# A change to a kernel

A Trainium2 kernel in raw Bass. Each change is traced through the code before it is run; then its result is given, and at the end why.

## The inputs

From the reference program:

~~~python
D_MODEL = 1024
BATCH = 1
SEQ = 1024
DEPTH = 1
DEC_BATCH = 8
DEC_SEQ = 1
PAST_LEN = 8192
PAGE_SIZE = 128
D_MIX = 2 * D_MODEL
SSD_WIDTH = D_MIX // 2
SSD_HEADDIM = 64
SSD_HEADS = SSD_WIDTH // SSD_HEADDIM
SSD_GROUPS = 2
SSD_STATE = 128
CONV_WIDTH = 4
CONV_DIM = SSD_WIDTH + 2 * SSD_GROUPS * SSD_STATE
SSD_CHUNK = 128
GLA_WIDTH = D_MIX - SSD_WIDTH
GLA_HEADS = 4
GLA_DV = GLA_WIDTH // GLA_HEADS
GLA_DK = GLA_DV // 2
GLA_KEY_WIDTH = GLA_HEADS * GLA_DK
GLA_GATE_RANK = 16
GLA_GATE_TAU = 16.0
GLA_CHUNK = 64
IN_SIZES = (SSD_WIDTH, CONV_DIM, SSD_HEADS, GLA_KEY_WIDTH, GLA_KEY_WIDTH, GLA_WIDTH, GLA_WIDTH, GLA_GATE_RANK)
D_IN_PROJ = sum(IN_SIZES)
PEER_HEADS = 8
PEER_NKEYS = 128
PEER_EXPERTS = PEER_NKEYS * PEER_NKEYS
PEER_TOPK = 16
PEER_DQ = 256
PEER_TOKEN_BLOCK = 128
N_MOD = 6
EPS = 1e-6
kernel_name = 'hymba_ssd_gla_peer_adaln_step'
~~~

The reference program's inputs, by name, type and shape:

~~~text
x_prompt: float32 [1, 1024, 1024]
x_sample: float32 [8, 1, 1024]
state_conv: float32 [1, 8, 3, 1536]
state_ssm: float32 [1, 8, 16, 64, 128]
state_gla: float32 [1, 8, 4, 128, 256]
c_prompt: float32 [1, 1024]
c_sample: float32 [8, 1024]
w_mod: float32 [1, 1024, 6144]
b_mod: float32 [1, 6144]
norm_mix: float32 [1, 1024]
norm_ffn: float32 [1, 1024]
w_in: float32 [1, 1024, 5664]
w_conv: float32 [1, 4, 1536]
b_conv: float32 [1, 1536]
dt_bias: float32 [1, 16]
a_log: float32 [1, 16]
d_skip: float32 [1, 16]
ssd_norm: float32 [1, 1024]
w_gate_up: float32 [1, 16, 512]
b_gate: float32 [1, 512]
gla_norm: float32 [1, 256]
w_out: float32 [1, 2048, 1024]
w_query: float32 [1, 1024, 2048]
sub_keys1: float32 [1, 8, 128, 128]
sub_keys2: float32 [1, 8, 128, 128]
expert_down: float32 [1, 16384, 1024]
expert_up: float32 [1, 16384, 1024]
norm_final: float32 [1024]
~~~

## The kernel

This version passes the check below. Parts that the changes do not touch are left out, as marked.

~~~python
from contextlib import ExitStack
import concourse.bass as bass
from concourse import mybir
F32 = mybir.dt.float32
F32R = mybir.dt.float32r
U32 = mybir.dt.uint32
ACT = mybir.ActivationFunctionType
ALU = mybir.AluOpType
AXX = mybir.AxisListType.X
P = 128
D = 1024
KD = D // P
SEQ = 1024
NT = SEQ // P
NS = 8
# ... lines 16 to 18 left out
MODS = 6 * D
NXBC = 12
NQK = 8
HS = 16
HP = 64
GH = 4
GV = 256
HALF = 64
PH = 8
TOPK = 16
SLOTS = PH * TOPK
RING = 8
GROUP = 4
EPS = 1e-6
LOWEST = -3.0e38
def bcast(ap, shape):
    return ap.to_broadcast(shape)
# ... lines 36 to 46 left out
class Chain:
    def __init__(self, eng, sem, base=0):
        self.eng, self.sem, self.base, self.n = eng, sem, base, 0
    def step(self, ins):
        ins.then_inc(self.sem, 1)
        self.n += 1
        self.eng.wait_ge(self.sem, self.base + self.n)
    def step_apart(self, ins):
        ins.then_inc(self.sem, 1)
        self.n += 1
        wait_apart(self.eng, self.sem, self.base + self.n)
    def mark(self, ins):
        ins.then_inc(self.sem, 1)
        self.n += 1
    def join(self):
        self.eng.wait_ge(self.sem, self.base + self.n)
class Prog:
    def __init__(self, nc, stack, io):
        self.nc, self.io = nc, io
# ... lines 66 to 79 left out
        self.ones = s("ones", [P, P])
# ... lines 81 to 91 left out
    def sem(self, name):
        handle = self.nc.alloc_semaphore(name=name)
        self.sems.append(handle)
        return handle
# ... lines 96 to 100 left out
    def bank(self, n, rows=P, cols=512, at=0):
        return self.ps[0:rows, n * 512 + at:n * 512 + at + cols]
def modulation(g, x, r):
    nc, io = g.nc, g.io
    NB = MODS // 512
    with ExitStack() as st:
        sb = lambda n, s: st.enter_context(nc.sbuf_tensor(n, s, F32))
        sem = lambda n: g.sem(n)
        c_sb = sb("c_sb", [NS + 1, D])
        sc_sb = sb("sc_sb", [NS + 1, D])
        cT = sb("cT", [P, KD, NS + 1])
        w = sb("w_mod_sb", [P, 2, KD, 512])
# ... lines 113 to 120 stand in the diff
        silu_done, cT_ps, cT_done = sem("m_silu_done"), sem("m_cT_ps"), sem("m_cT_done")
        prod, summed, stored = sem("m_prod"), sem("m_summed"), sem("m_stored")
        block = st.enter_context(nc.Block())
        @block.sync
        def _(sp):
            sp.dma_start(c_sb[:], io["c_all"]).then_inc(c_in, 16)
# ... lines 127 to 138 stand in the diff
        @block.gpsimd
        def _(pool):
            for t, v in ((g.ident, 0.0), (g.tri, 1.0), (g.later, 1.0), (g.ones, 1.0),
                         (g.sel8, 1.0), (g.eye8, 1.0), (g.eps, EPS)):
                nc.gpsimd.memset(t[:], v).then_inc(consts0, 1)
            nc.gpsimd.iota(g.iota16[:], [[1, TOPK]], base=0, channel_multiplier=0,
# ... lines 145 to 163 left out
        def _(act):
            act.wait_ge(c_in, 16)
            nc.scalar.activation(sc_sb[:], c_sb[:], ACT.Silu).then_inc(silu_done, 1)
            act.wait_ge(cT_ps, 1)
# ... lines 168 to 177 stand in the diff
            act.wait_ge(consts0, 8)
            nc.scalar.activation(lr[:], ms[:], ACT.Ln, scale=1.0 / D, bias=g.eps[:]).then_inc(logged, 1)
            act.wait_ge(logged, 1)
            nc.scalar.activation(r[:], lr[:], ACT.Exp, scale=-0.5).then_inc(r_ready, 1)
            act.wait_ge(r_ready, 1)
        @block.tensor
        def _(pe):
# ... lines 185 to 191 left out
            with pe.Fori(0, NB // 2) as i:
                for b in range(2):
                    pe.wait_ge(w_in[b], i * 16 + 16)
# ... lines 195 to 197 left out
                    last.then_inc(prod, 1)
                pe.wait_ge(summed, i * 2 + 2)
        @block.vector
        def _(dve):
            nc.vector.memset(ms[:], 0.0).then_inc(ms_set, 1)
            dve.wait_ge(bm_in, 16)
            with dve.Fori(0, NB // 2) as i:
                for b in range(2):
                    dve.wait_ge(prod, i * 2 + b + 1)
                    cols = bass.ds((i * 2 + b) * 512, 512)
                    nc.vector.tensor_tensor(mod[:, cols], g.bank(2 + b, rows=NS + 1), bm[:, cols],
                                            ALU.add).then_inc(summed, 1)
def norm_in(g, x, r, hT):
    nc, io = g.nc, g.io
    with ExitStack() as st:
        sb = lambda n, s: st.enter_context(nc.sbuf_tensor(n, s, F32))
        sem = lambda n: g.sem(n)
# ... lines 215 to 248 left out
        def _(dve):
# ... lines 250 to 255 left out
            def tile(n, b, rs, later):
# ... lines 257 to 259 left out
                row = x[0:rs, bass.ds(n, 1), :].squeeze(1)
# ... lines 261 to 276 left out
        def _(pe):
            def tile(n, b, rs, later):
# ... lines 279 to 281 left out
                for k in range(KD):
                    at = 2 * b * 512 + k * P
# ... lines 284 to 287 left out
def projections(g, hT):
    nc, io = g.nc, g.io
    with ExitStack() as st:
        sb = lambda n, s: st.enter_context(nc.sbuf_tensor(n, s, F32))
        sem = lambda n: g.sem(n)
# ... lines 293 to 309 left out
        sb = lambda n, s, dt=F32: chan_mem.enter_context(nc.sbuf_tensor(n, s, dt))
# ... lines 311 to 318 left out
        w_in, par_in = [sem("p_w_in0"), sem("p_w_in1")], [sem("p_par_in0"), sem("p_par_in1")]
# ... lines 320 to 454 left out
        sb = lambda n, s, dt=F32: row_mem.enter_context(nc.sbuf_tensor(n, s, dt))
# ... lines 456 to 459 left out
        with nc.Block() as block:
# ... lines 461 to 479 left out
            def _(pe):
                def block_rows(i, first):
                    for b in range(2):
                        pe.wait_ge(wt_split, i * 2 + b + 1)
                        for t in range(NRT):
# ... lines 485 to 488 left out
                            for k in range(KD):
                                rows = slice(t * P, t * P + rs)
# ... lines 491 to 517 left out
        sb = lambda n, s, dt=F32: st.enter_context(nc.sbuf_tensor(n, s, dt))
# ... lines 519 to 529 left out
        with nc.Block() as block:
# ... lines 531 to 610 left out
            def _(act):
# ... lines 612 to 617 left out
                A(gT[:].rearrange("p (j c) -> p j c", c=THIRD), src, ACT.Copy).then_inc(gts, 1)
# ... lines 619 to 623 left out
                for n, (rs, ts) in enumerate(parts):
                    A(dm[0:rs, ts, :], dm[0:rs, ts, :], ACT.Ln, bias=1.0).then_inc(dlog, 1)
# ... lines 626 to 630 left out
                for n, dst in enumerate((g.ecum, g.etoend, g.etot)):
                    A(dst[:].rearrange("p t h -> p (t h)"), g.bank(4, cols=P, at=n * P), ACT.Exp).then_inc(decs, 1)
                act.wait_ge(dready, 2)
                A(g.edta[:], g.dta[0:NS, NT, :], ACT.Exp).then_inc(decs, 1)
# ... lines 635 to 637 left out
class Output:
    def __init__(self, g, st, pre, rows):
        nc = g.nc
        self.g, self.rows = g, rows
        sb = lambda n, s: st.enter_context(nc.sbuf_tensor(pre + n, s, F32))
        sem = lambda n: g.sem(pre + n)
        self.w = sb("w_out", [P, 2 * KD, D])
        self.cat, self.catT = sb("cat", [P, 2 * D]), sb("catT", [P, 2 * KD, P])
        self.x, self.x1, self.h2 = sb("x", [P, D]), sb("x1", [P, D]), sb("h2", [P, D])
        self.junk = sb("junk", [P, D])
# ... lines 648 to 650 left out
        self.w_in, self.mods_in, self.scaled = sem("w_out_in"), sem("mods_in"), sem("scaled")
        self.x_in, self.cat_ready = sem("x_in"), sem("cat_ready")
        self.catT_ps, self.catT_kept, self.prod = sem("catT_ps"), sem("catT_kept"), sem("prod")
        self.gated, self.x1_ready, self.r2_ready = sem("gated"), sem("x1_ready"), sem("r2_ready")
        self.h2_scaled, self.h2_ready = sem("h2_scaled"), sem("h2_ready")
        self.ach, self.x1_stored, self.h2_stored = sem("oach"), sem("x1_stored"), sem("h2_stored")
    def load_constants(self, sp):
        g, io, rs = self.g, self.g.io, self.rows
        take = lambda a: (g.mod_d[0:NS, a * D:(a + 1) * D] if rs == NS
                          else g.mod_d[NS, a * D:(a + 1) * D].partition_broadcast(P))
        sp.dma_start(self.norm[0:rs, :], io["norm_ffn"].partition_broadcast(rs)).then_inc(self.mods_in, 16)
# ... lines 662 to 668 stand in the diff
        s = self.scale2[0:rs, :]
        self.g.nc.vector.scalar_tensor_tensor(out=s, in0=s, scalar=1.0, in1=self.norm[0:rs, :],
                                              op0=ALU.add, op1=ALU.mult).then_inc(self.scaled, 1)
        dve.wait_ge(self.scaled, 1)
    def turn(self, pe, n):
        g, rs = self.g, self.rows
        pe.wait_ge(self.cat_ready, n + 1)
        for half in range(2):
# ... lines 677 to 681 left out
    def product(self, pe, n, ks, first):
        g, rs = self.g, self.rows
        if ks.start == 0:
            pe.wait_ge(self.w_in, 16)
# ... lines 686 to 693 left out
        if ks.stop == 2 * KD:
            last.then_inc(self.prod, 1)
    def keep_turned(self, act, n):
        g, A, rs = self.g, self.g.nc.scalar.activation, self.rows
        for half in range(2):
            act.wait_ge(self.catT_ps, n * 2 + half + 1)
            src = g.ps[:, (4 + 2 * half) * 512:][:, 0:KD * P].rearrange("p (k r) -> p k r", r=P)[:, :, 0:rs]
            A(self.catT[:, half * KD:(half + 1) * KD, 0:rs], src, ACT.Copy).then_inc(self.catT_kept, 1)
    def norm2(self, act, n):
        g, A, rs = self.g, self.g.nc.scalar.activation, self.rows
        act.wait_ge(self.x1_ready, n + 1)
        act.wait_ge(self.scaled, 1)
        ch = Chain(act, self.ach, n * 2)
        ch.step(A(self.junk[0:rs, :], self.x1[0:rs, :], ACT.Square, accum_out=self.ms[0:rs, 0:1]))
        ch.step(A(self.ms[0:rs, 1:2], self.ms[0:rs, 0:1], ACT.Ln, scale=1.0 / D, bias=g.eps[0:rs, :]))
        A(self.r[0:rs, :], self.ms[0:rs, 1:2], ACT.Exp, scale=-0.5).then_inc(self.r2_ready, 1)
        act.wait_ge(self.r2_ready, n + 1)
    def residual(self, dve, n, first):
        g, V, rs = self.g, self.g.nc.vector, self.rows
# ... lines 713 to 719 left out
    def modulate(self, dve, n, first):
        V, rs = self.g.nc.vector, self.rows
# ... lines 722 to 724 left out
        V.scalar_tensor_tensor(out=self.h2[0:rs, :], in0=self.x1[0:rs, :], scalar=self.r[0:rs, :],
                               in1=self.scale2[0:rs, :], op0=ALU.mult, op1=ALU.mult).then_inc(self.h2_scaled, 1)
        dve.wait_ge(self.h2_scaled, n + 1)
        V.tensor_tensor(self.h2[0:rs, :], self.h2[0:rs, :], self.shift2[0:rs, :], ALU.add).then_inc(self.h2_ready, 1)
        dve.wait_ge(self.h2_ready, n + 1)
    def store(self, eng, n, row):
        g, rs = self.g, self.rows
        rows = bass.ds(row, rs)
        wait_apart(eng, self.x1_ready, n + 1)
        eng.dma_start(g.x1_d[rows, :], self.x1[0:rs, :]).then_inc(self.x1_stored, 16)
        wait_apart(eng, self.h2_ready, n + 1)
        eng.dma_start(g.h2_d[rows, :], self.h2[0:rs, :]).then_inc(self.h2_stored, 16)
def mix_prompt(g):
    nc, io = g.nc, g.io
    R = HS // 2
    QS = float(P) ** -0.5
    with ExitStack() as st:
        sb = lambda n, s: st.enter_context(nc.sbuf_tensor("x_" + n, s, F32))
        sem = lambda n: g.sem("x_" + n)
# ... lines 744 to 753 left out
        dskip, ssdn, glan = sb("dskip", [P, HS]), sb("ssdn", [P, D]), sb("glan", [P, GV])
        msy, ry, mso, ro = sb("msy", [P, 4]), sb("ry", [P, 2]), sb("mso", [P, 8]), sb("ro", [P, GH])
        consts_in, xbc_in, gla_in, zgv_in = sem("consts_in"), sem("xbc_in"), sem("gla_in"), sem("zgv_in")
# ... lines 757 to 766 left out
        VSTEPS, ASTEPS = 6, 4
        block = st.enter_context(nc.Block())
        head = lambda t, h: t[:, h, :]
# ... lines 770 to 778 stand in the diff
                    sp.wait_ge(y_ps, n)
                sp.dma_start(xbc[:], g.xbc_d[:, :, rows].rearrange("c p t -> p c t")).then_inc(xbc_in, 16)
                if not first:
                    sp.wait_ge(gprod, n)
                sp.dma_start(qk[:], g.qk_d[:, :, rows].rearrange("c p t -> p c t")).then_inc(gla_in, 16)
                sp.dma_start(cum[:], g.cum_d[:, :, rows].rearrange("c p t -> p c t")).then_inc(gla_in, 16)
                if not first:
                    sp.wait_ge(out.cat_ready, n)
                    sp.wait_ge(gs_ps, n)
                sp.dma_start(zgv[:], g.proj_d[rows, :, :]).then_inc(zgv_in, 16)
            def load_x(n, first):
                if not first:
# ... lines 791 to 797 stand in the diff
                load(n, False)
# ... lines 799 to 812 left out
        def _(pe):
            mm, tr = nc.tensor.matmul, nc.tensor.transpose
# ... lines 815 to 887 left out
        def _(act):
            A = nc.scalar.activation
            def tile(n, stage):
# ... lines 891 to 893 left out
                A(b_rows[:].rearrange("p c n -> p (c n)"), g.bank(4, cols=2 * P), ACT.Copy).then_inc(xs_kept, 1)
                for half in range(2):
                    act.wait_ge(seg_ps, n * 2 + half + 1)
                    A(dec[:, half * R:(half + 1) * R, :].rearrange("p h t -> p (h t)"),
                      g.ps[:, (6, 2)[half] * 512:((6, 2)[half] + 2) * 512], ACT.Exp).then_inc(dec_ready, 1)
# ... lines 899 to 903 left out
                A(ecg[:], cum[:], ACT.Exp).then_inc(gexp, 1)
# ... lines 905 to 912 left out
                A(ry[:], msy[:, 2:4], ACT.Exp, scale=-0.5).then_inc(ry_ready, 1)
                act.wait_ge(ry_ready, n + 1)
                act.wait_ge(ke_ps, n + 1)
                A(keT[:].rearrange("p h d -> p (h d)"), g.bank(4), ACT.Copy).then_inc(ke_kept, 1)
# ... lines 917 to 922 left out
                A(ro[:], mso[:, 4:8], ACT.Exp, scale=-0.5).then_inc(ro_ready, 1)
# ... lines 924 to 933 left out
        def _(dve):
            V, stt = nc.vector, nc.vector.scalar_tensor_tensor
            V.memset(S[:], 0.0).then_inc(s_ready, 1)
# ... lines 937 to 943 stand in the diff
                V.tensor_tensor(dec[:], bcast(dta.unsqueeze(2), [P, HS, P]), bcast(g.tri[:].unsqueeze(1), [P, HS, P]),
# ... lines 945 to 947 left out
                V.tensor_tensor(cb[:], g.bank(4, cols=2 * P, at=2 * P).rearrange("p (c t) -> p c t", c=2),
                                bcast(g.tri[:].unsqueeze(1), [P, 2, P]), ALU.mult).then_inc(xdt_ready, 1)
# ... lines 950 to 953 left out
                V.tensor_tensor(by_half(d1), by_half(cum), bcast(by_half(cum)[:, :, HALF // 2:HALF // 2 + 1],
                                                                 [P, 2 * GH, HALF]), ALU.subtract).then_inc(gdiff, 1)
                seam = bcast(cum[:, :, HALF - 1:HALF], [P, GH, HALF])
                V.tensor_tensor(ref2[:, :, 0:HALF], seam, cum[:, :, 0:HALF], ALU.subtract).then_inc(gdiff, 1)
                V.tensor_tensor(ref2[:, :, HALF:P], cum[:, :, HALF:P], seam, ALU.subtract).then_inc(gdiff, 1)
                V.tensor_tensor(end[:], bcast(cum[:, :, P - 1:P], [P, GH, P]), cum[:], ALU.subtract).then_inc(gdiff, 1)
                for c in range(2):
                    dve.wait_ge(dec_ready, n * 2 + c + 1)
                    m = dec[:, c * R:(c + 1) * R, :]
                    V.tensor_tensor(m, m, bcast(cb[:, c:c + 1, :], [P, R, P]), ALU.mult).then_inc(m_ready, 1)
# ... lines 964 to 971 left out
                V.tensor_tensor(end[:], k, end[:], ALU.mult).then_inc(gprod, 1)
# ... lines 973 to 978 stand in the diff
                V.tensor_tensor(yb[:], yb[:], g.ps[:, 6 * 512:8 * 512].rearrange("p (h c) -> p h c", c=HP), ALU.add).then_inc(y_used, 1)
                dve.wait_ge(y_used, n + 1)
                ch.mark(V.tensor_tensor(S[:], S[:], per_head(g.etot, n), ALU.mult))
                ch.step(V.tensor_tensor(yb[:], yb[:], yt[:], ALU.add))
# ... lines 983 to 986 left out
                V.tensor_tensor(S[:], S[:], g.ps[:, 4 * 512:6 * 512].rearrange("p (h c) -> p h c", c=HP),
                                ALU.add).then_inc(s_ready, 1)
# ... lines 989 to 1024 left out
def mix_sample(g):
    nc, io = g.nc, g.io
    HC = HS // 2
    QS = float(P) ** -0.5
    with ExitStack() as st:
        sb = lambda n, s: st.enter_context(nc.sbuf_tensor("s_" + n, s, F32))
        sem = lambda n: g.sem("s_" + n)
        out = Output(g, st, "so_", NS)
        xbc, qk, cum, zgv = sb("xbc", [P, NXBC, NS]), sb("qk", [P, NQK, NS]), sb("cum", [P, GH, NS]), sb("zgv", [NS, 3, D])
# ... lines 1034 to 1052 stand in the diff
        e_ready, v_ps, g_new, o_ps, o_r = sem("e_ready"), sem("v_ps"), sem("g_new"), sem("o_ps"), sem("o_r")
# ... lines 1054 to 1059 stand in the diff
            sp.dma_start(qk[:], g.qk_d[:, :, SEQ:ROWS].rearrange("c p t -> p c t")).then_inc(small_in, 16)
            sp.dma_start(cum[:], g.cum_d[:, :, SEQ:ROWS].rearrange("c p t -> p c t")).then_inc(small_in, 16)
            sp.dma_start(zgv[:], g.proj_d[SEQ:ROWS, :, :]).then_inc(small_in, 16)
            sp.dma_start(dskip[:], io["d_skip"].partition_broadcast(NS)).then_inc(small_in, 16)
            sp.dma_start(ssdn[:], io["ssd_norm"].partition_broadcast(NS)).then_inc(small_in, 16)
            sp.dma_start(glan[:], io["gla_norm"].partition_broadcast(NS)).then_inc(small_in, 16)
            sp.dma_start(out.x[0:NS, :], io["x_sample"]).then_inc(out.x_in, 16)
# ... lines 1067 to 1069 left out
            for b in range(NS):
                sp.wait_ge(s_new, b + 1)
# ... lines 1072 to 1077 stand in the diff
            out.store(sp, 0, SEQ)
            sp.wait_ge(g_out, 16 * NS)
            sp.wait_ge(out.x1_stored, 16)
# ... lines 1081 to 1086 stand in the diff
            T = nc.gpsimd.tensor_tensor
            pool.wait_ge(turn_kept, 1)
# ... lines 1089 to 1094 stand in the diff
                T(GS[:, b], GS[:, b], bcast(ela[:, :, b:b + 1], [P, GH, GV]), ALU.mult).then_inc(g_decayed, 1)
            pool.wait_ge(none_stored, 16)
        @block.tensor
        def _(pe):
            mm, tr = nc.tensor.matmul, nc.tensor.transpose
# ... lines 1100 to 1104 left out
            for n, src in enumerate((dtx, da)):
                for c in range(HC):
                    last = tr(g.bank(3, cols=NS, at=(n * HC + c) * NS), src[:, c * P:(c + 1) * P], g.ident[0:NS, 0:NS])
            last.then_inc(turn_ps, 1)
            for b in range(NS):
                if b >= 2:
                    pe.wait_ge(s_new, b - 1)
                mm(g.bank(4 + b % 2), g.sel8[:, b, :], bc[:], start=True, stop=True).then_inc(bc_ps, 1)
            pe.wait_ge(s_new, NS)
# ... lines 1114 to 1121 stand in the diff
                    for part in range(2):
# ... lines 1123 to 1133 stand in the diff
        @block.scalar
        def _(act):
            A = nc.scalar.activation
            ch = Chain(act, ach)
            act.wait_ge(rows_ps, 1)
            A(xr[:], g.ps[0:NS, 0:D], ACT.Copy)
            A(bc[:], g.bank(2, rows=NS), ACT.Copy).then_inc(rows_kept, 1)
            act.wait_ge(turn_ps, 1)
# ... lines 1142 to 1147 stand in the diff
            ch.step(ins)
            ch.step(A(ms[:, 2:4], ms[:, 0:2], ACT.Ln, scale=2.0 / D, bias=g.eps[0:NS, :]))
            A(r[:, 0:2], ms[:, 2:4], ACT.Exp, scale=-0.5).then_inc(yr, 1)
            act.wait_ge(o_ps, 1)
            for h in range(GH):
                ins = A(junk[:, h * GV:(h + 1) * GV], g.ps[0:NS, 2 * 512 + h * GV:2 * 512 + (h + 1) * GV], ACT.Square,
# ... lines 1154 to 1156 left out
            A(r[:, 2:6], ms[:, 8:12], ACT.Exp, scale=-0.5).then_inc(o_r, 1)
# ... lines 1158 to 1160 left out
        def _(dve):
# ... lines 1162 to 1172 left out
            split_low(nc, v[1][:], v[0][:], zgv[:, 2, :]).then_inc(v_split, 1)
# ... lines 1174 to 1188 stand in the diff
            dve.wait_ge(yT_ps, 1)
            ch.step(V.tensor_tensor(heads(xr[:]), heads(xr[:]), per_head(dskip[:]), ALU.mult))
            ch.step(V.tensor_tensor(y[:], g.ps[0:NS, 0:D], xr[:], ALU.add))
            V.tensor_tensor(y[:], y[:], zgv[:, 0, :], ALU.mult).then_inc(y_done, 1)
# ... lines 1193 to 1199 stand in the diff
                ch.step(V.tensor_tensor(tv, g.ps[:, (4 + 2 * (b % 2)) * 512:(6 + 2 * (b % 2)) * 512].rearrange("p (h v) -> p h v", h=GH),
                                        bcast(qk[:, GH:NQK, b:b + 1], [P, GH, GV]), ALU.mult))
                dve.wait_ge(g_decayed, b + 1)
                V.tensor_tensor(gs_b, gs_b, tv, ALU.add).then_inc(g_new, 1)
                dve.wait_ge(g_new, b + 1)
# ... lines 1205 to 1211 left out
            for h in range(GH):
                ins = stt(out=out.cat[0:NS, D + h * GV:D + (h + 1) * GV],
                          in0=g.ps[0:NS, 2 * 512 + h * GV:2 * 512 + (h + 1) * GV], scalar=r[:, 2 + h:3 + h],
                          in1=glan[:], op0=ALU.mult, op1=ALU.mult)
            ch.step(ins)
            V.tensor_tensor(out.cat[0:NS, D:2 * D], out.cat[0:NS, D:2 * D], zgv[:, 1, :], ALU.mult).then_inc(out.cat_ready, 1)
            out.residual(dve, 0, True)
# ... lines 1219 to 1225 stand in the diff
        sb = lambda n, s, dt=F32: st.enter_context(nc.sbuf_tensor("r_" + n, s, dt))
        sem = lambda n: g.sem("r_" + n)
        self.wq, self.keys = sb("wq", [P, 4, KD, 512]), sb("keys", [P, 2 * PH, P])
        self.h2 = sb("h2", [P, D])
        self.h2T, self.qT = sb("h2T", [P, KD, P]), sb("qT", [P, 2 * PH, P])
        self.work = sb("work", [P, 2 * PH, P])
        self.v, self.iu, self.inum = (sb("v", [P, 2 * PH, TOPK]), sb("iu", [P, 2 * PH, TOPK], U32),
                                      sb("inum", [P, 2 * PH, TOPK]))
        self.top, self.pos = sb("top", [P, PH, TOPK]), sb("pos", [P, PH, TOPK], U32)
        self.part = sb("part", [P, 2, PH, TOPK], U32)
        self.row = sb("row", [P, 2, PH, TOPK])
        self.total, self.e = sb("total", [P, PH]), sb("e", [P, PH, TOPK])
        self.gate, self.num = sb("gate", [P, SLOTS]), sb("num", [P, SLOTS])
# ... lines 1239 to 1242 left out
        self.shifted, self.e_ready, self.chosen, self.numbered, self.gated = (
            sem("shifted"), sem("e_ready"), sem("chosen"), sem("numbered"), sem("gated"))
# ... lines 1245 to 1281 left out
    def scalar(self, act, n):
        g, A = self.g, self.g.nc.scalar.activation
        act.wait_ge(self.h2T_ps, n + 1)
        A(self.h2T[:].rearrange("p k r -> p (k r)"), g.ps[:, 2 * 512:4 * 512], ACT.Copy).then_inc(self.h2T_kept, 1)
        yield
        def scores(b):
            act.wait_ge(self.s_ps, n * 4 + b + 1)
            A(self.work[:, b * 4:(b + 1) * 4, :].rearrange("p k r -> p (k r)"), g.bank(4 + b),
              ACT.Copy).then_inc(self.s_kept, 1)
        for b in range(4):
            act.wait_ge(self.q_ps, n * 4 + b + 1)
            A(self.qT[:, b * 4:(b + 1) * 4, :].rearrange("p k r -> p (k r)"), g.bank(4 + b), ACT.Copy).then_inc(self.q_kept, 1)
            yield
            if b:
                scores(b - 1)
# ... lines 1297 to 1305 stand in the diff
            for u in us:
                last = V.max(vals[:, u, first:first + 8], src(u))
            ch.step_apart(last)
            yield
            for u in us:
                last = V.max_index(idxs[:, u, first:first + 8], vals[:, u, first:first + 8], src(u))
# ... lines 1312 to 1318 left out
    def vector(self, dve, n):
        V = self.g.nc.vector
        ch = Chain(dve, self.vch, n * self.VSTEPS)
# ... lines 1322 to 1324 left out
        H = PH // 2
        pair = [P, H, TOPK, TOPK]
        for half in range(2):
# ... lines 1328 to 1330 left out
            hs, us = slice(half * H, half * H + H), slice(half * PH, half * PH + PH)
# ... lines 1332 to 1351 left out
            dve.wait_ge(self.chosen, n * 4 + 2 * half + 1)
            ks = slice(half * (SLOTS // 2), (half + 1) * (SLOTS // 2))
            V.scalar_tensor_tensor(out=self.num[:, ks], in0=self.row[:, 0, hs].rearrange("p h k -> p (h k)"),
                                   scalar=float(P), in1=self.row[:, 1, hs].rearrange("p h k -> p (h k)"),
                                   op0=ALU.mult, op1=ALU.add).then_inc(self.chosen, 1)
# ... lines 1357 to 1372 stand in the diff
        sb = lambda n, s: st.enter_context(g.nc.sbuf_tensor("f_" + n, s, F32))
        sem = lambda n: g.sem("f_" + n)
        self.x1, self.gate2, self.final, self.y = sb("x1", [P, D]), sb("gate2", [P, D]), sb("final", [P, D]), sb("y", [P, D])
        self.ms, self.r = sb("ms", [P, 2]), sb("r", [P, 1])
        self.consts_in, self.x1_in, self.ach = sem("consts_in"), sem("x1_in"), sem("ach")
        self.sum_read, self.x2_ready, self.r_ready, self.y_ready = (sem("sum_read"), sem("x2_ready"), sem("r_ready"),
                                                                    sem("y_ready"))
        self.stored = sem("stored")
    def add(self, dve, n, rs):
        g, V = self.g, self.g.nc.vector
# ... lines 1383 to 1386 left out
        V.tensor_tensor(self.x1[0:rs, :], self.y[0:rs, :], self.x1[0:rs, :], ALU.add).then_inc(self.x2_ready, 1)
    def scale(self, dve, n, rs):
        dve.wait_ge(self.r_ready, n + 1)
        self.g.nc.vector.scalar_tensor_tensor(out=self.y[0:rs, :], in0=self.x1[0:rs, :], scalar=self.r[0:rs, :],
                                              in1=self.final[0:rs, :], op0=ALU.mult, op1=ALU.mult).then_inc(self.y_ready, 1)
    def scalar(self, act, n, rs):
        g, A = self.g, self.g.nc.scalar.activation
        act.wait_ge(self.x2_ready, n + 1)
        ch = Chain(act, self.ach, n * 2)
        ch.step(A(self.y[0:rs, :], self.x1[0:rs, :], ACT.Square, accum_out=self.ms[0:rs, 0:1]))
        ch.step(A(self.ms[0:rs, 1:2], self.ms[0:rs, 0:1], ACT.Ln, scale=1.0 / D, bias=g.eps[0:rs, :]))
# ... lines 1398 to 1406 stand in the diff
def experts(g):
    nc, io = g.nc, g.io
    NG = SLOTS // GROUP
    with ExitStack() as st:
        sb = lambda n, s, dt=F32: st.enter_context(nc.sbuf_tensor("e_" + n, s, dt))
        sem = lambda n: g.sem("e_" + n)
        rt, fin = Router(g, st), Finish(g, st)
        buf = [sb(f"buf{s}", [P, 2 * D]) for s in range(RING)]
        idx, gate, h2 = sb("idx", [P, SLOTS], U32), sb("gate", [P, SLOTS]), sb("h2", [P, D])
# ... lines 1416 to 1419 left out
        dotted, wch, weighed, summed = sem("dotted"), sem("wch"), sem("weighed"), sem("summed")
        idxT, turned = sb("idxT", [P, NS], U32), sb("turned", [P, 2, NS])
# ... lines 1422 to 1428 left out
        HALF_SLOTS = SLOTS // 2
        PER = 16 * (SLOTS // RING)
        @block.sync
        def _(sp):
            sp.sem_inc(fin.stored, 16)
            sp.dma_start(rt.h2[:], g.h2_d[0:P, :]).then_inc(rt.h2_in, 16)
            rt.load_constants(sp)
            sp.dma_start(fin.gate2[:], g.mod_d[NS, 5 * D:6 * D].partition_broadcast(P)).then_inc(fin.consts_in, 16)
            sp.dma_start(fin.final[:], io["norm_final"].partition_broadcast(P)).then_inc(fin.consts_in, 16)
            def store_y(n):
                sp.wait_ge(fin.y_ready, n + 1)
                sp.dma_start(io["y_p"][bass.ds(n * P, P), :], fin.y[:]).then_inc(fin.stored, 16)
            def tile(n, first):
                sp.wait_ge(h2_kept, n + 1)
                sp.dma_start(rt.h2[:], g.h2_d[bass.ds(n * P + P, P), :]).then_inc(rt.h2_in, 16)
                if not first:
                    store_y(n - 1)
                sp.dma_start(fin.x1[:], g.x1_d[bass.ds(n * P, P), :]).then_inc(fin.x1_in, 16)
# ... lines 1447 to 1455 left out
            sp.dma_start(fin.x1[0:NS, :], g.x1_d[SEQ:ROWS, :]).then_inc(fin.x1_in, 16)
# ... lines 1457 to 1460 left out
        def _(pool):
# ... lines 1462 to 1464 left out
            def tile(n):
                for k in range(SLOTS):
                    wait_apart(pool, summed, n * SLOTS + k + 1)
                    if k in (0, HALF_SLOTS - RING):
                        half = 0 if k == 0 else 1
                        ks = slice(half * HALF_SLOTS, (half + 1) * HALF_SLOTS)
                        wait_apart(pool, rt.numbered, n * 2 + half + 1)
                        nc.gpsimd.tensor_copy(idx[:, ks], rt.idx[:, ks]).then_inc(idx_kept, 1)
                        wait_apart(pool, idx_kept, n * 2 + half + 1)
# ... lines 1474 to 1481 left out
        def _(pe):
            pe.sem_inc(summed, RING)
            drive(rt.tensor(pe, 0), 99)
            def tile(n, first):
                route = rt.tensor(pe, n + 1)
                for k in range(SLOTS):
# ... lines 1488 to 1495 left out
                    if k % GROUP == GROUP - 1:
                        drive(route, PE_PIECES.get(k // GROUP, 0))
# ... lines 1498 to 1504 stand in the diff
            pe.wait_ge(fin.sum_read, NT)
            for b in range(NS):
                pe.wait_ge(s_weighed, b + 1)
                for cols in range(2):
                    last = nc.tensor.matmul(g.bank(cols, rows=NS), wpad[:, b, :],
                                            buf[b % RING][:, D + cols * 512:D + (cols + 1) * 512],
                                            start=(b == 0), stop=(b == NS - 1))
                last.then_inc(s_summed, 1)
# ... lines 1513 to 1525 stand in the diff
                    for k in range(q * GROUP, (q + 1) * GROUP):
                        last = A(wts[:, k:k + 1], acts[:, k:k + 1], ACT.Copy, scale=gate[:, k:k + 1])
                    ch.step(last)
# ... lines 1529 to 1534 stand in the diff
            tile(0, True)
            with act.Fori(1, NT) as n:
                tile(n, False)
            act.wait_ge(turn_ps, 1)
            A(turned[:].rearrange("p a b -> p (a b)"), g.bank(2, cols=2 * NS), ACT.Copy).then_inc(turn_kept, 1)
# ... lines 1540 to 1545 left out
        def _(dve):
            V = nc.vector
            def dot(s, row, out, sem):
# ... lines 1549 to 1555 stand in the diff
                if not first:
                    dve.wait_ge(dotted, n * SLOTS)
                V.tensor_copy(h2[:], rt.h2[:]).then_inc(h2_kept, 1)
                dve.wait_ge(h2_kept, n + 1)
                for k in range(SLOTS):
# ... lines 1561 to 1566 stand in the diff
                        fin.add(dve, n - 1, P)
                    if k == 2 * GROUP - 1 and not first:
                        fin.scale(dve, n - 1, P)
            tile(0, True)
            with dve.Fori(1, NT) as n:
                tile(n, False)
            dve.wait_ge(turn_kept, 1)
            V.tensor_copy(idxT[:], turned[:, 0, :]).then_inc(idxT_ready, 1)
# ... lines 1575 to 1607 left out
def laid_out(np, x):
# ... lines 1609 to 1611 left out
    w_in = f["w_in"][0]
    cuts = np.cumsum([0, D, NXBC * P, HS, GH * P, GH * P, D, D, 16])
    z, xbc, dt, q, k, v, go, gate = (w_in[:, a:b] for a, b in zip(cuts[:-1], cuts[1:]))
# ... lines 1615 to 1639 left out
    io = {}
    for n, a in arrays.items():
        io[n] = nc.dram_tensor(f"in_{n}", a.shape, mybir.dt.from_np(a.dtype), kind="ExternalInput").ap()
    for n, shape in OUTS.items():
        io[n] = nc.dram_tensor(f"out_{n}", shape, F32, kind="ExternalOutput").ap()
# ... lines 1645 to 1659 left out
~~~

## The check

Each version is built for the chip and then run in the instruction-level simulator with its race detector on. The run must end, and the outputs must be finite and agree with the reference within bounds. A version can fail by a data race, a semaphore race, a deadlock, NaN or inf, wrong values, a read of memory that it has not written, or a refusal by the build. The simulator fills memory that was never written with NaN and refuses most reads of bytes that still belong to an earlier tile. The race detector takes semaphore waits and drains, with what follows from them, as order. Queue order serves between TensorE's matmuls and transposes, except in the row-tile case below; on another engine it does not order a compute instruction's write after an earlier compute instruction's read, whatever the distance. It also counts as data races, when nothing orders them, two engines on one PSUM bank and 32-partition quadrant, reads included; two matmuls from different row tiles of one tiling mode into one bank and quadrant; and two Pool instructions in which different Q7 cores both read or both write the same 16 partitions, the cores being counted from each operand's start partition. A wait on an engine's compute instruction covers its earlier compute instructions. Most reads of SBUF or PSUM bytes last written under another tensor's name are refused, padding included.

## Change 1, to the kernel above

~~~diff
--- before.py
+++ after.py
@@ -113,8 +113,9 @@
         bm = sb("bm", [NS + 1, MODS])
         mod = sb("mod", [NS + 1, MODS])
         sq, ms, lr = sb("m_sq", [P, D]), sb("m_ms", [P, NT + 1]), sb("m_lr", [P, NT + 1])
-        x_in, xs_in, ms_set, squared, logged, r_ready = (sem("m_x_in"), sem("m_xs_in"), sem("m_ms_set"),
-                                                         sem("m_squared"), sem("m_logged"), sem("m_r_ready"))
+        x_in = [sem(f"m_x_in{t}") for t in range(NT)]
+        xs_in, ms_set, squared, logged, r_ready = (sem("m_xs_in"), sem("m_ms_set"),
+                                                   sem("m_squared"), sem("m_logged"), sem("m_r_ready"))
         c_in, bm_in = sem("m_c_in"), sem("m_bm_in")
         w_in = [sem("m_w_in0"), sem("m_w_in1")]
         consts0, consts = sem("m_consts0"), sem("m_consts")
@@ -127,12 +128,13 @@
             sp.dma_start(bm[:], io["b_mod"].partition_broadcast(NS + 1)).then_inc(bm_in, 16)
             for b in range(2):
                 sp.dma_start(w[:, b], io["w_mod"][b]).then_inc(w_in[b], 16)
-            sp.dma_start(x[:, 0:NT, :], io["x_prompt"].rearrange("(t p) d -> p t d", p=P)).then_inc(x_in, 16)
             sp.dma_start(x[0:NS, NT, :], io["x_sample"]).then_inc(xs_in, 16)
-            with sp.Fori(0, NB // 2 - 1) as i:
-                for b in range(2):
-                    sp.wait_ge(prod, i * 2 + b + 1)
-                    sp.dma_start(w[:, b], io["w_mod"][bass.ds(i * 2 + b + 2, 1)].squeeze(0)).then_inc(w_in[b], 16)
+            for n in range(2, NB):
+                sp.wait_ge(prod, n - 1)
+                sp.dma_start(w[:, n % 2], io["w_mod"][n]).then_inc(w_in[n % 2], 16)
+                if n - 2 < NT:
+                    t = n - 2
+                    sp.dma_start(x[:, t, :], io["x_prompt"][t * P:(t + 1) * P, :]).then_inc(x_in[t], 16)
             sp.wait_ge(summed, NB)
             sp.dma_start(g.mod_d, mod[:]).then_inc(stored, 16)
             sp.wait_ge(stored, 16)
@@ -168,10 +170,12 @@
             nc.scalar.activation(cT[:].rearrange("p k r -> p (k r)"), g.bank(0, cols=KD * (NS + 1)),
                                  ACT.Copy).then_inc(cT_done, 1)
             act.wait_ge(ms_set, 1)
-            act.wait_ge(x_in, 16)
-            act.wait_ge(xs_in, 16)
             for t in range(NT + 1):
                 rs = P if t < NT else NS
+                if t < NT:
+                    act.wait_ge(x_in[t], 16)
+                else:
+                    act.wait_ge(xs_in, 16)
                 nc.scalar.activation(sq[0:rs, :], x[0:rs, t, :], ACT.Square,
                                      accum_out=ms[0:rs, t:t + 1]).then_inc(squared, 1)
                 act.wait_ge(squared, t + 1)
@@ -662,7 +666,8 @@
         sp.dma_start(self.gate1[0:rs, :], take(2)).then_inc(self.mods_in, 16)
         sp.dma_start(self.shift2[0:rs, :], take(3)).then_inc(self.mods_in, 16)
         sp.dma_start(self.scale2[0:rs, :], take(4)).then_inc(self.mods_in, 16)
-        sp.dma_start(self.w[:], io["w_out"]).then_inc(self.w_in, 16)
+    def load_weights(self, sp):
+        sp.dma_start(self.w[:], self.g.io["w_out"]).then_inc(self.w_in, 16)
     def prepare(self, dve):
         rs = self.rows
         dve.wait_ge(self.mods_in, 64)
@@ -770,9 +775,6 @@
         per_head = lambda t, n: bcast(t[:, bass.ds(n, 1), :].squeeze(1).unsqueeze(2), [P, HS, HP])
         @block.sync
         def _(sp):
-            sp.dma_start(dskip[:], io["d_skip"].partition_broadcast(P)).then_inc(consts_in, 16)
-            sp.dma_start(ssdn[:], io["ssd_norm"].partition_broadcast(P)).then_inc(consts_in, 16)
-            sp.dma_start(glan[:], io["gla_norm"].partition_broadcast(P)).then_inc(consts_in, 16)
             def load(n, first):
                 rows = bass.ds(n * P, P)
                 if not first:
@@ -791,7 +793,11 @@
                     sp.wait_ge(out.x1_ready, n)
                 sp.dma_start(out.x[:], io["x_prompt"][bass.ds(n * P, P), :]).then_inc(out.x_in, 16)
             load(0, True)
+            sp.dma_start(dskip[:], io["d_skip"].partition_broadcast(P)).then_inc(consts_in, 16)
+            sp.dma_start(ssdn[:], io["ssd_norm"].partition_broadcast(P)).then_inc(consts_in, 16)
+            sp.dma_start(glan[:], io["gla_norm"].partition_broadcast(P)).then_inc(consts_in, 16)
             out.load_constants(sp)
+            out.load_weights(sp)
             load_x(0, True)
             load(1, False)
             with sp.Fori(2, NT) as n:
@@ -937,7 +943,6 @@
             V.memset(GS[:], 0.0).then_inc(gs_ready, 1)
             dve.wait_ge(s_ready, 1)
             dve.wait_ge(gs_ready, 1)
-            dve.wait_ge(consts_in, 48)
             def tile(n, stage):
                 ch = Chain(dve, vch, n * VSTEPS)
                 dta = g.dta[:, bass.ds(n, 1), :].squeeze(1)
@@ -973,6 +978,8 @@
                 if stage >= 2:
                     out.modulate(dve, n - 2, stage == 2)
                 dve.wait_ge(y_ps, n + 1)
+                if stage == 0:
+                    dve.wait_ge(consts_in, 48)
                 V.tensor_tensor(yt[:], xs[:], bcast(dskip[:].unsqueeze(2), [P, HS, HP]), ALU.mult)
                 ch.step(V.tensor_tensor(yb[:], g.ps[:, 2 * 512:4 * 512].rearrange("p (h c) -> p h c", c=HP),
                                         per_head(g.ecum, n), ALU.mult))
@@ -1034,19 +1041,21 @@
         S = sb("S", [P, NS, HC, P])
         xr, bc, dtx, da = sb("xr", [NS, D]), sb("bc", [NS, 4 * P]), sb("dtx", [NS, D]), sb("da", [NS, D])
         turned = sb("turned", [P, 2, HC, NS])
-        t, yT = sb("t", [P, HC, P]), sb("yT", [P, HC, NS])
+        ts, yT = [sb("t0", [P, HC, P]), sb("t1", [P, HC, P])], sb("yT", [P, HC, NS])
         ela, qpad = sb("ela", [P, GH, NS]), sb("qpad", [P, GH, NS, NS])
         dskip, ssdn, glan = sb("dskip", [NS, HS]), sb("ssdn", [NS, D]), sb("glan", [NS, GV])
-        y, junk = sb("y", [NS, D]), sb("junk", [NS, D])
+        y, junk = sb("y", [NS, D]), out.x1[0:NS, :]
         v = [st.enter_context(nc.sbuf_tensor(f"s_v_{part}", [NS, D], F32R)) for part in ("high", "low")]
         sel8 = st.enter_context(nc.sbuf_tensor("s_sel8", [NS, NS, P], F32R))
         ms, r = sb("ms", [NS, 12]), sb("r", [NS, 6])
+        b_spread, b_kept = [out.catT[:, 2 * i:2 * i + 2, :] for i in range(2)], sem("b_kept")
+        zero, zero_ready = sb("zero", [P, NS]), sem("zero_ready")
         none, none_ready, none_stored = out.h2[0:TILED - ROWS, :], sem("none_ready"), sem("none_stored")
         small_in, xbc_in = sem("small_in"), sem("xbc_in")
         S_in = [sem(f"S_in{b}") for b in range(NS)]
         GS_in = [sem(f"GS_in{b}") for b in range(NS)]
         v_high, v_split = sem("v_high"), sem("v_split")
-        s_decayed, g_decayed = sem("s_decayed"), sem("g_decayed")
+        s_decayed, g_decayed, s_input = sem("s_decayed"), sem("g_decayed"), sem("s_input")
         rows_ps, rows_kept, pre, turn_ps, turn_kept = (sem("rows_ps"), sem("rows_kept"), sem("pre"), sem("turn_ps"),
                                                        sem("turn_kept"))
         bc_ps, s_new, yT_ps, y_done, yr = sem("bc_ps"), sem("s_new"), sem("yT_ps"), sem("y_done"), sem("yr")
@@ -1054,6 +1063,10 @@
         vch, ach, s_out, g_out = sem("vch"), sem("ach"), sem("s_out"), sem("g_out")
         block = st.enter_context(nc.Block())
         GS = S[:].rearrange("p b c n -> p b (c n)").rearrange("p b (h v) -> p b h v", h=GH)
+        by_group = lambda ap: ap.rearrange("p (g r) n -> p g r n", g=2)
+        def c_spread(b):
+            return bcast(g.bank(4 + b % 2, cols=2 * P, at=2 * P).rearrange("p (g n) -> p g n", g=2).unsqueeze(2),
+                         [P, 2, HC // 2, P])
         @block.sync
         def _(sp):
             sp.dma_start(xbc[:], g.xbc_d[:, :, SEQ:ROWS].rearrange("c p t -> p c t")).then_inc(xbc_in, 16)
@@ -1072,6 +1085,7 @@
                 sp.dma_start(io["ssm_s"][:, b], S[:, b]).then_inc(s_out, 16)
                 sp.wait_ge(s_out, 16 * (b + 1))
                 sp.dma_start(GS[:, b], io["state_gla"][:, b]).then_inc(GS_in[b], 16)
+            out.load_weights(sp)
             for b in range(NS):
                 sp.wait_ge(g_new, b + 1)
                 sp.dma_start(io["gla_s"][:, b], GS[:, b]).then_inc(g_out, 16)
@@ -1081,6 +1095,7 @@
             sp.wait_ge(out.h2_stored, 16)
         @block.gpsimd
         def _(pool):
+            nc.gpsimd.memset(zero[:], 0.0).then_inc(zero_ready, 1)
             nc.gpsimd.memset(none, 0.0).then_inc(none_ready, 1)
             pool.wait_ge(none_ready, 1)
             pool.dma_start(g.h2_d[ROWS:TILED, :], none).then_inc(none_stored, 16)
@@ -1089,6 +1104,11 @@
             for b in range(NS):
                 pool.wait_ge(S_in[b], 16)
                 T(S[:, b], S[:, b], bcast(turned[:, 1, :, b:b + 1], [P, HC, P]), ALU.mult).then_inc(s_decayed, 1)
+                pool.wait_ge(b_kept, b + 1)
+                if b >= 2:
+                    pool.wait_ge(s_new, b - 1)
+                T(by_group(ts[b % 2][:]), bcast(b_spread[b % 2].unsqueeze(2), [P, 2, HC // 2, P]), by_group(bcast(turned[:, 0, :, b:b + 1], [P, HC, P])),
+                  ALU.mult).then_inc(s_input, 1)
             pool.wait_ge(e_ready, 1)
             for b in range(NS):
                 pool.wait_ge(GS_in[b], 16)
@@ -1114,8 +1134,10 @@
             for c in range(HC):
                 last = tr(g.ps[0:NS, c * P:(c + 1) * P], yT[:, c, :], g.ident[:])
             last.then_inc(yT_ps, 1)
-            pe.wait_ge(v_split, 1)
-            for b in range(NS):
+            pe.wait_ge(zero_ready, 1)
+            for n in (2, 3):
+                mm(g.bank(n, rows=NS), zero[:], bcast(g.ones[:].unsqueeze(1), [P, 4, P]), start=True, stop=False)
+            def spread_v(b):
                 if b >= 2:
                     pe.wait_ge(g_new, b - 1)
                 for half in range(2):
@@ -1123,11 +1145,15 @@
                         last = mm(g.bank(4 + 2 * (b % 2) + half), sel8[:, b, :],
                                   v[part][:, half * 512:(half + 1) * 512], start=(part == 0), stop=(part == 1))
                 last.then_inc(v_ps, 1)
-            pe.wait_ge(g_new, NS)
-            for h in range(GH):
-                for b in range(NS):
+            pe.wait_ge(v_split, 1)
+            spread_v(0)
+            for b in range(NS):
+                if b + 1 < NS:
+                    spread_v(b + 1)
+                pe.wait_ge(g_new, b + 1)
+                for h in range(GH):
                     last = mm(g.ps[0:NS, 2 * 512 + h * GV:2 * 512 + (h + 1) * GV], qpad[:, h, b, :], GS[:, b, h, :],
-                              start=(b == 0), stop=(b == NS - 1))
+                              start=False, stop=(b == NS - 1 and h % 2 == 1))
             last.then_inc(o_ps, 1)
             out.turn(pe, 0)
             out.product(pe, 0, range(0, 2 * KD), True)
@@ -1142,6 +1168,12 @@
             A(turned[:].rearrange("p a c b -> p (a c b)"), g.bank(3, cols=2 * HC * NS), ACT.Copy).then_inc(turn_kept, 1)
             act.wait_ge(small_in, 96)
             A(ela[:], cum[:], ACT.Exp).then_inc(e_ready, 1)
+            for b in range(NS):
+                act.wait_ge(bc_ps, b + 1)
+                if b >= 2:
+                    act.wait_ge(s_input, b - 1)
+                A(b_spread[b % 2].rearrange("p g n -> p (g n)"), g.bank(4 + b % 2, cols=2 * P),
+                  ACT.Copy).then_inc(b_kept, 1)
             act.wait_ge(y_done, 1)
             for c in range(2):
                 ins = A(junk[:, c * 512:(c + 1) * 512], y[:, c * 512:(c + 1) * 512], ACT.Square, accum_out=ms[:, c:c + 1])
@@ -1174,15 +1206,11 @@
             dve.wait_ge(turn_kept, 1)
             for b in range(NS):
                 s_b = S[:, b]
-                dve.wait_ge(bc_ps, b + 1)
-                row = lambda n: bcast(g.bank(4 + b % 2, cols=2 * P, at=n * 2 * P).rearrange(
-                    "p (g n) -> p g n", g=2).unsqueeze(2), [P, 2, HC // 2, P])
-                by_group = lambda ap: ap.rearrange("p (g r) n -> p g r n", g=2)
-                ch.step(V.tensor_tensor(by_group(t[:]), row(0), by_group(bcast(turned[:, 0, :, b:b + 1], [P, HC, P])),
-                                        ALU.mult))
+                t = ts[b % 2]
                 dve.wait_ge(s_decayed, b + 1)
+                dve.wait_ge(s_input, b + 1)
                 ch.step(V.tensor_tensor(s_b, s_b, t[:], ALU.add))
-                ch.step(V.tensor_tensor(by_group(t[:]), by_group(s_b), row(1), ALU.mult))
+                ch.step(V.tensor_tensor(by_group(t[:]), by_group(s_b), c_spread(b), ALU.mult))
                 V.tensor_reduce(yT[:, :, b:b + 1].squeeze(2), t[:], AXX, ALU.add).then_inc(s_new, 1)
                 dve.wait_ge(s_new, b + 1)
             dve.wait_ge(small_in, 96)
@@ -1193,7 +1221,7 @@
             ch.step(V.tensor_scalar(qk[:, 0:GH, :], qk[:, 0:GH, :], QS, None, ALU.mult))
             ch.mark(V.tensor_tensor(qpad[:], bcast(qk[:, 0:GH, :].unsqueeze(3), [P, GH, NS, NS]),
                                     bcast(g.eye8[:].unsqueeze(1), [P, GH, NS, NS]), ALU.mult))
-            tv = t[:].rearrange("p c n -> p (c n)").rearrange("p (h v) -> p h v", h=GH)
+            tv = ts[0][:].rearrange("p c n -> p (c n)").rearrange("p (h v) -> p h v", h=GH)
             for b in range(NS):
                 gs_b = GS[:, b]
                 dve.wait_ge(v_ps, b + 1)
@@ -1219,7 +1247,7 @@
             dve.wait_ge(none_stored, 16)
             out.modulate(dve, 0, True)
 class Router:
-    VSTEPS = 50
+    VSTEPS = 52
     def __init__(self, g, st):
         nc = g.nc
         self.g = g
@@ -1297,9 +1325,11 @@
                 yield
         scores(3)
         yield
-        act.wait_ge(self.shifted, n + 1)
-        A(self.e[:], self.e[:], ACT.Exp).then_inc(self.e_ready, 1)
-        yield
+        for half in range(2):
+            hs = slice(half * (PH // 2), (half + 1) * (PH // 2))
+            act.wait_ge(self.shifted, n * 2 + half + 1)
+            A(self.e[:, hs], self.e[:, hs], ACT.Exp).then_inc(self.e_ready, 1)
+            yield
     def top16(self, ch, vals, idxs, src, us):
         V = self.g.nc.vector
         for first in (0, 8):
@@ -1357,16 +1387,16 @@
             dve.wait_ge(self.chosen, n * 4 + 2 * half + 2)
             V.tensor_copy(self.idx[:, ks], self.num[:, ks]).then_inc(self.numbered, 1)
             yield
-        V.tensor_tensor(self.e[:], self.top[:], bcast(self.top[:, :, 0:1], [P, PH, TOPK]),
-                        ALU.subtract).then_inc(self.shifted, 1)
-        yield
-        dve.wait_ge(self.e_ready, n + 1)
-        ch.step(V.tensor_reduce(self.total[:], self.e[:], AXX, ALU.add))
-        ch.step(V.reciprocal(self.total[:], self.total[:]))
+            V.tensor_tensor(self.e[:, hs], self.top[:, hs], bcast(self.top[:, hs, 0:1], [P, H, TOPK]),
+                            ALU.subtract).then_inc(self.shifted, 1)
+            yield
+            dve.wait_ge(self.e_ready, n * 2 + half + 1)
+            ch.step(V.tensor_reduce(self.total[:, hs], self.e[:, hs], AXX, ALU.add))
+            ch.step(V.reciprocal(self.total[:, hs], self.total[:, hs]))
+            V.tensor_tensor(self.gate[:, ks].rearrange("p (h k) -> p h k", k=TOPK), self.e[:, hs],
+                            bcast(self.total[:, hs].unsqueeze(2), [P, H, TOPK]), ALU.mult).then_inc(self.gated, 1)
+            yield
         assert ch.n == self.VSTEPS, ch.n
-        V.tensor_tensor(self.gate[:].rearrange("p (h k) -> p h k", k=TOPK), self.e[:],
-                        bcast(self.total[:].unsqueeze(2), [P, PH, TOPK]), ALU.mult).then_inc(self.gated, 1)
-        yield
 class Finish:
     def __init__(self, g, st):
         self.g = g
@@ -1398,9 +1428,11 @@
         A(self.r[0:rs, :], self.ms[0:rs, 1:2], ACT.Exp, scale=-0.5).then_inc(self.r_ready, 1)
         act.wait_ge(self.r_ready, n + 1)
 PE_PIECES = {q: 1 for q in range(1, 14)}
-ACT_PIECES = {q: 1 for q in (2, 4, 6, 7, 9, 10, 12, 13, 14, 27)}
-DVE_PIECES = {8: 2, 9: 3, 11: 2, 12: 3, 13: 2, 14: 2, 15: 2, 16: 2, 17: 3, 18: 2, 19: 3, 20: 3, 21: 2, 22: 3, 23: 3,
-              24: 3, 25: 2, 26: 1, 28: 1}
+ACT_PIECES = {q: 1 for q in (2, 4, 6, 7, 9, 10, 12, 13, 14, 18, 26)}
+DVE_PIECES = {8: 2, 9: 3, 11: 2, 12: 3, 13: 2, 14: 2, 15: 2, 16: 2, 17: 4, 19: 4, 20: 4, 21: 3, 22: 3, 23: 3,
+              24: 3, 25: 3, 27: 1}
+FIRST_ACT_PIECES = {6: 1}
+FIRST_DVE_PIECES = {0: 4, 1: 4, 2: 4, 3: 4, 4: 3, 5: 3, 7: 1}
 def drive(pieces, count):
     for _ in range(count):
         next(pieces, None)
@@ -1498,7 +1530,7 @@
             tile(0, True)
             with pe.Fori(1, NT) as n:
                 tile(n, False)
-            pe.wait_ge(rt.gated, NT + 1)
+            pe.wait_ge(rt.gated, 2 * (NT + 1))
             for m, src in enumerate((rt.num, rt.gate)):
                 last = nc.tensor.transpose(g.bank(2, cols=NS, at=m * NS), src[0:NS, :], g.ident[0:NS, 0:NS])
             last.then_inc(turn_ps, 1)
@@ -1513,13 +1545,17 @@
         @block.scalar
         def _(act):
             A = nc.scalar.activation
-            drive(rt.scalar(act, 0), 99)
+            own = rt.scalar(act, 0)
+            drive(own, 10)
             def tile(n, first):
-                ch = Chain(act, wch, n * (1 + 2 * NG))
+                ch = Chain(act, wch, n * (2 + 2 * NG))
                 route = rt.scalar(act, n + 1)
-                act.wait_ge(rt.gated, n + 1)
-                ch.step(A(gate[:], rt.gate[:], ACT.Copy))
                 for q in range(NG):
+                    if q in (0, NG // 2):
+                        half = 0 if q == 0 else 1
+                        gs = slice(half * HALF_SLOTS, (half + 1) * HALF_SLOTS)
+                        act.wait_ge(rt.gated, n * 2 + half + 1)
+                        ch.step(A(gate[:, gs], rt.gate[:, gs], ACT.Copy))
                     ks = slice(q * GROUP, (q + 1) * GROUP)
                     act.wait_ge(dotted, n * SLOTS + (q + 1) * GROUP)
                     ch.step(A(acts[:, ks], dots[:, ks], ACT.Gelu))
@@ -1529,6 +1565,8 @@
                     for k in range(q * GROUP, (q + 1) * GROUP):
                         act.wait_ge(summed, n * SLOTS + k + 1)
                         A(diag[:, k % RING, :], g.ident[:], ACT.Copy, scale=wts[:, k:k + 1]).then_inc(weighed, 1)
+                    if first:
+                        drive(own, FIRST_ACT_PIECES.get(q, 0))
                     drive(route, ACT_PIECES.get(q, 0))
                     if q == 0 and not first:
                         fin.scalar(act, n - 1, P)
@@ -1549,7 +1587,8 @@
                 down = buf[s][:, 0:D]
                 V.scalar_tensor_tensor(out=down, in0=down, scalar=1.0, in1=row, op0=ALU.mult, op1=ALU.mult,
                                        accum_out=out).then_inc(sem, 1)
-            drive(rt.vector(dve, 0), 99)
+            own = rt.vector(dve, 0)
+            drive(own, 23)
             dve.wait_ge(fin.consts_in, 32)
             def tile(n, first):
                 route = rt.vector(dve, n + 1)
@@ -1561,6 +1600,8 @@
                     dve.wait_ge(landed[k % RING], n * PER + 16 * (k // RING) + 16)
                     dot(k % RING, h2[:], dots[:, k:k + 1], dotted)
                     if k % GROUP == GROUP - 1:
+                        if first:
+                            drive(own, FIRST_DVE_PIECES.get(k // GROUP, 0))
                         drive(route, DVE_PIECES.get(k // GROUP, 0))
                     if k == GROUP - 1 and not first:
                         dve.wait_ge(summed, n * SLOTS + RING)
~~~

### Trace

1. Hunks in order.
- `x_in` becomes eight semaphores. The `x_prompt` load is split into eight tile loads between `w_mod` loads, and ACT waits per tile.
- `Output.load_weights` is split out of `load_constants`.
- `mix_prompt`: `dskip`, `ssdn` and `glan` load after `load(0)`, and the DVE wait for 48 moves into stage 0.
- `mix_sample`: `t` becomes `ts[0..1]`; `junk` becomes `out.x1`; `b_spread` lies in `out.catT`; `zero`, `b_kept`, `s_input` and `zero_ready` are new. Pool forms the input product. PE seeds banks 2 and 3 with zeros and interleaves output products with `spread_v`.
- Router: exp, total and gate go by halves, with `VSTEPS` 52. Piece tables change, and the first route's second half runs inside tile 0.
- Experts: `gate` is copied by halves, and the final `gated` target is `2 * (NT + 1)`.

2. Modulation. NB = 6144/512 = 12, so n runs 2 to 11.
- n = 2 waits `prod` 1 and loads `w[:, 0]`, then x tile 0. n = 6 waits 5, then loads tile 4. n = 9 loads tile 7, and n = 10, 11 load no x. All eight tiles are loaded.
- Weight slot n % 2 was last read by product n - 2, whose count is `prod` n - 1, as waited.
- Can ACT waiting on `x_in[t]` stop PE? ACT issues `cT_done` before those waits, and in their loops PE and DVE proceed on `w_in`, `prod` and `summed` alone. ACT waits 16 on each tile's own semaphore, so no partial DMA completions mix. This closes.

3. `mix_prompt`. `load(0, True)` skips its guarded waits, so moving the constants behind it adds no dependency. `if stage == 0: dve.wait_ge(consts_in, 48)` stands directly before the `dskip` product, the first printed use, and later tiles follow on DVE. `load_weights` is called right after `load_constants`, and `mods_in` still reaches 64 from its four DMAs. In `mix_sample`, `out.load_weights(sp)` follows the state loop. `product` waits `w_in` 16, and nothing in the state loop needs that product.

4. Sample B spread, ACT to Pool.
- b = 0: ACT waits `bc_ps` 1 and copies bank 4 columns 0:256 into `catT[:, 0:2, :]`. Pool waits `b_kept` 1 and writes `ts[0]`. DVE waits `s_input` 1.
- b = 2: PE waits `s_new` 1 before overwriting bank 4. Does that cover ACT's read as well as DVE's? DVE's item 0 waited `s_input` 1, which followed `b_kept` 1, so both are covered.
- ACT at b = 2 waits `s_input` 1, so Pool has finished reading `b_spread[0]`. Pool waits `s_new` 1 before writing `ts[0]`, so DVE's reduction is over.
- b = 7: ACT waits `s_input` 6, Pool `s_new` 6, DVE `s_input` 8. The other slot holds item 6. No cycle appears.

5. Could ACT and DVE meet in one PSUM bank? DVE's `c_spread(b)` reads columns 256:512 of bank 4 + b % 2 only after `s_input` b + 1, hence after ACT's copy for b. ACT's next copy is in the other bank. Its copy for b + 2 needs PE's rewrite, which waits for `s_new` b + 1. No overlap is possible.

6. Is the new Pool instruction legal? Inputs are `b_spread` and `turned`, output is `ts`, all in SBUF. The Trainium skill's PSUM page forbids Pool a PSUM operand, and the ACT copy keeps PSUM out. Shapes are [P, 2, 4, P] on all three. `turned` was waited for by `turn_kept`. Each operand starts at partition 0, so every Q7 core stays on its own 16 partitions.

7. Aliases.
- `b_spread` occupies `catT` rows 0:4. `keep_turned` overwrites them only after `catT_ps`, behind `cat_ready`, which DVE raises after all eight `s_input` waits. Pool's reads are finished.
- `junk` is `x1[0:NS]`. ACT's norm squares write it, and DVE writes `x1` in `residual`, after the `r[:, 2+h]` products that depend on ACT's results. The wait on `o_r` is in lines left out, as is `residual`'s body. The names remain those of the same tensors.
- SBUF: `t1` adds 4096 bytes, the separate `junk` frees 4096, and `zero` adds 32 bytes. Growth is small.

8. Zero seed. Pool memsets `zero`, and PE waits `zero_ready`. The product has [P, 8] stationary and [P, 4, 128] moving, giving 8 rows by 512 columns. `g.ones` was filled in modulation. Output and moving operand have equal counts but different dimension structure. The Trainium skill gives the 512-column limit but does not say how the builder compares shapes, so some risk remains there.
- Are banks 2 and 3 free? ACT's bank 2 copy precedes `rows_kept`, its bank 3 copy precedes `turn_kept`, and PE has waited `s_new` 8 behind both.
- Accumulation: one `start=True` product per bank covers all 512 columns, clears the bits and then sets them. Heads 0, 1 then add in bank 2 and heads 2, 3 in bank 3, all with `start=False`. By the Trainium skill's PSUM page, interleaved heads would clear each other only through a second start. The only starts in between are `spread_v`'s, in banks 4 to 7.

9. `spread_v` order.
- `spread_v(0)` writes banks 4, 5 after `s_new` 8, and `spread_v(1)` writes 6, 7. PE then waits `g_new` 1 and multiplies `GS[:, 0]`.
- b = 1: `spread_v(2)` waits `g_new` 1, already met, and rewrites banks 4, 5, which DVE read for item 0. PE then waits `g_new` 2.
- b = 7: no spread, wait 8, and the stops fall at h = 1 and h = 3.
- DVE item b needs `v_ps` b + 1, given before PE waits `g_new` b + 1, so there is no deadlock. `qpad` is an earlier DVE instruction, covered by `g_new`.
- `tv` uses `ts[0]` after Pool's last `s_input`, and the SP store of `GS` only reads.

10. Router counts. Printed steps after selection were two and become four, so 50 + 2 = 52.
- The old DVE table sums to 44: 42 pieces plus shift and gate, and it reaches 21 at q = 17. The new table reaches 22 at q = 17 and sums to 46, that is 23 per half. Part of the generator is left out, but the two totals agree.
- ACT: 1 + 7 + 1 + 2 = 11 pieces, and the table has 11 entries. `drive(own, 10)` includes exp of half 0.

11. Steady tile. DVE shifts half 0 at q = 17, ACT takes exp at q = 18, DVE waits `e_ready` at q = 19. Half 1 goes at 25, 26 and 27. ACT q = 18 needs `dotted` 76, counted before DVE's q = 19 piece.
First tile: DVE's extra pieces sum 4·4 + 3 + 3 = 22 through q = 5. ACT does exp half 1 at q = 6, and DVE's last piece is at q = 7. The next route starts at q = 8, so the two `vch` ranges do not interleave. Pool needs the second `numbered` only at k = 56. No cycle.

12. Could tile n + 1 overwrite `rt.gate` before ACT copies it? Half 1 is copied at q = 16. DVE writes the new half 1 only after ACT's exp at q = 26, through `e_ready`. Half 0 is copied at q = 0 and rewritten after q = 18's exp. `work` half 1 is rewritten by ACT at q = 13, after `dotted` 56, which follows the own pieces. SP's reload of `rt.h2` waits `h2_kept`; DVE's half 0 behind it descends from `h2T_ps`, so PE's reads are covered.

13. Chain and totals. ACT steps per tile are 2 + 2·32, matching the base. Local `gate` halves are rewritten after stepped reads. Routes 0 to 8 give 18 increments of `gated`, which is `2 * (NT + 1)`.

14. No printed line yields a fault. The riskiest access is the interleaved accumulation into banks 2 and 3, closed by the full-width `start=True` zero product behind `s_new` 8 and by `start=False` on every head. Left-out lines and the three-dimensional moving operand carry the remaining risk. The forecast is a pass.

Verdict before the run: it passes the check (chance of passing: 85 in 100).

### Result

The version passed the check.

## Why change 1 passed

A near version was refused by the build:

~~~text
AssertionError: ran out of SBUF while allocating tensor s_b_spread0 (dt.float32[128, 2, 128]); need 1024B, have 488B (base=228856, top=229344)
  line 1646, in build: g.phase(mix_sample)
  line 98, in phase: emit(self, *args)
  line 1051, in mix_sample: b_spread, b_kept = [sb(f"b_spread{i}", [P, 2, P]) for i in range(2)], sem("b_kept")
  line 1037, in <lambda>: sb = lambda n, s: st.enter_context(nc.sbuf_tensor("s_" + n, s, F32))
~~~

From that version to this one:

~~~diff
--- before.py
+++ after.py
@@ -1049,5 +1049,5 @@
         sel8 = st.enter_context(nc.sbuf_tensor("s_sel8", [NS, NS, P], F32R))
         ms, r = sb("ms", [NS, 12]), sb("r", [NS, 6])
-        b_spread, b_kept = [sb(f"b_spread{i}", [P, 2, P]) for i in range(2)], sem("b_kept")
+        b_spread, b_kept = [out.catT[:, 2 * i:2 * i + 2, :] for i in range(2)], sem("b_kept")
         zero, zero_ready = sb("zero", [P, NS]), sem("zero_ready")
         none, none_ready, none_stored = out.h2[0:TILED - ROWS, :], sem("none_ready"), sem("none_stored")
@@ -1108,5 +1108,5 @@
                 if b >= 2:
                     pool.wait_ge(s_new, b - 1)
-                T(by_group(ts[b % 2][:]), bcast(b_spread[b % 2][:].unsqueeze(2), [P, 2, HC // 2, P]), by_group(bcast(turned[:, 0, :, b:b + 1], [P, HC, P])),
+                T(by_group(ts[b % 2][:]), bcast(b_spread[b % 2].unsqueeze(2), [P, 2, HC // 2, P]), by_group(bcast(turned[:, 0, :, b:b + 1], [P, HC, P])),
                   ALU.mult).then_inc(s_input, 1)
             pool.wait_ge(e_ready, 1)
@@ -1173,5 +1173,5 @@
                 if b >= 2:
                     act.wait_ge(s_input, b - 1)
-                A(b_spread[b % 2][:].rearrange("p g n -> p (g n)"), g.bank(4 + b % 2, cols=2 * P),
+                A(b_spread[b % 2].rearrange("p g n -> p (g n)"), g.bank(4 + b % 2, cols=2 * P),
                   ACT.Copy).then_inc(b_kept, 1)
             act.wait_ge(y_done, 1)
~~~

Space in `mix_sample` was the tightest point. The near version asked for two tensors `b_spread{i}` of `[P, 2, P]` in F32. Each takes 2·128·4 = 1024 bytes per partition, and the message gives "need 1024B, have 488B" at the first: 229344 − 228856 = 488. The builder therefore refused it. The rule is the builder's own allocation limit, shown by the message.

The version that passes takes both tiles from memory already reserved: `out.catT[:, 2 * i:2 * i + 2, :]`. No allocation remains there, and `zero`, with 8·4 = 32 bytes, fits in 488. The rest is balanced: `t1` adds 4096 bytes and turning `junk` into `out.x1[0:NS, :]` frees 4096.

The alias must also be safe in time. Pool reads `b_spread` before each `s_input` increment. DVE takes `dve.wait_ge(s_input, b + 1)` for all eight items before it raises `out.cat_ready`. `turn` waits for that in `pe.wait_ge(self.cat_ready, n + 1)`, and `keep_turned` waits for `catT_ps` before writing `catT`. Within the loop, `act.wait_ge(s_input, b - 1)` keeps ACT from overwriting a slot that Pool still reads. The near run shows only the space refusal; removing any of these waits was not run.

On a chip. No chip run of this version is shown, and a pass in the simulator leaves that open.

The trace in hindsight. The forecast was right. Step 7 came nearest: it set `t1` and the freed `junk` at 4096 bytes each, `zero` at 32, and closed the `catT` reuse. It did not say why the tiles lie there, and step 14 named the accumulation in banks 2 and 3 as riskiest, while the near version failed on space. Steps 7, 10 and 12 lean partly on left-out lines: `residual` and the `o_r` wait, the piece total of the generator, and the reads of `rt.h2`. The pass settles, for builder and simulator, step 8's doubt about the `[P, 4, 128]` moving operand and step 10's count of 52 steps.

To carry over. When a change adds staging tiles to a nearly full SBUF phase, check both sides of placing them in an existing tensor: the bytes it avoids allocating, and the semaphore chain from the last staged read to that tensor's next write.
